# A change to a kernel

A Trainium2 kernel in Tile. Each change is traced through the code before it is run; then its result is given, and at the end why.

## The inputs

From the reference program:

~~~python
D_MODEL = 1024
BATCH = 1
SEQ = 256
DEPTH = 2
HEAD_DIM = 64
ROPE_THETA = 10000.0
NORM_EPS = 1e-6
Q_BLOCK = 128
NEG_INF = -1e30
FORCE_SELECT = 1e9
NSA_HEADS = 8
NSA_KV_GROUPS = 2
NSA_HEADS_PER_GROUP = NSA_HEADS // NSA_KV_GROUPS
NSA_CMP_LEN = 32
NSA_CMP_STRIDE = 16
NSA_SEL_LEN = 64
NSA_SEL_TOPK = 16
NSA_WINDOW = 512
NSA_BRANCHES = 3
MOBA_HEADS = 8
MOBA_BLOCK = 256
MOBA_TOPK = 3
MEM_LEN = 256
MEM_HEADS = 4
RET_HEADS = 4
RET_QK_DIM = D_MODEL // RET_HEADS
RET_V_DIM = 2 * D_MODEL // RET_HEADS
RET_CHUNK = 128
NSA_Q_W = NSA_HEADS * HEAD_DIM
NSA_KV_W = NSA_KV_GROUPS * HEAD_DIM
MOBA_W = MOBA_HEADS * HEAD_DIM
MEM_W = MEM_HEADS * HEAD_DIM
RET_QK_W = RET_HEADS * RET_QK_DIM
RET_V_W = RET_HEADS * RET_V_DIM
EVEN_SPLITS = (NSA_Q_W, NSA_KV_W, NSA_KV_W, NSA_KV_W, NSA_KV_W, NSA_KV_W, NSA_KV_W,
               NSA_BRANCHES * NSA_HEADS, NSA_Q_W,
               MOBA_W, MOBA_W, MOBA_W, MOBA_W,
               MEM_W, MEM_W)
def setup_inputs(seed: int = 0) -> dict:
    key = jax.random.key(seed)
    ks = jax.random.split(key, 24)
    def nrm(k, shape, scale):
        return jax.random.normal(k, shape, jnp.float32) * scale
    def gain(k):
        return 1.0 + nrm(k, (D_MODEL,), 0.02)
    x = nrm(ks[0], (BATCH, SEQ, D_MODEL), 1.0)
    mem = nrm(ks[1], (BATCH, MEM_LEN, D_MODEL), 1.0)
    positions = jnp.broadcast_to(jnp.arange(SEQ, dtype=jnp.int32)[None, :], (BATCH, SEQ))
    cmp_in = NSA_CMP_LEN * HEAD_DIM
    return {
        'x': x,
        'mem': mem,
        'positions': positions,
        'l0_norm_g': gain(ks[2]),
        'l0_w_in': nrm(ks[3], (D_MODEL, EVEN_IN_W), D_MODEL ** -0.5),
        'l0_nsa_gate_b': nrm(ks[4], (NSA_BRANCHES * NSA_HEADS,), 0.1),
        'l0_cmp_pe_k': nrm(ks[5], (NSA_CMP_LEN, HEAD_DIM), 0.1),
        'l0_cmp_w1_k': nrm(ks[6], (NSA_CMP_LEN, HEAD_DIM, HEAD_DIM), cmp_in ** -0.5),
        'l0_cmp_w2_k': nrm(ks[7], (HEAD_DIM, HEAD_DIM), HEAD_DIM ** -0.5),
        'l0_cmp_pe_v': nrm(ks[8], (NSA_CMP_LEN, HEAD_DIM), 0.1),
        'l0_cmp_w1_v': nrm(ks[9], (NSA_CMP_LEN, HEAD_DIM, HEAD_DIM), cmp_in ** -0.5),
        'l0_cmp_w2_v': nrm(ks[10], (HEAD_DIM, HEAD_DIM), HEAD_DIM ** -0.5),
        'l0_w_mem_kv': nrm(ks[11], (D_MODEL, 2 * MEM_W), D_MODEL ** -0.5),
        'l0_w_out': nrm(ks[12], (EVEN_OUT_W, D_MODEL), EVEN_OUT_W ** -0.5),
        'l1_norm_g': gain(ks[13]),
        'l1_w_in': nrm(ks[14], (D_MODEL, ODD_IN_W), D_MODEL ** -0.5),
        'l1_w_mem_kv': nrm(ks[15], (D_MODEL, 2 * MEM_W), D_MODEL ** -0.5),
        'l1_w_out': nrm(ks[16], (ODD_OUT_W, D_MODEL), ODD_OUT_W ** -0.5),
        'mem_norm_g': gain(ks[17]),
        'final_norm_g': gain(ks[18]),
    }
def setup_inputs(seed=0):
    import zlib
    import numpy as np
    out = dict(_drawn_inputs(seed))
    spreads = {}
    factors = {'l0_norm_g': 8.0,
     'l0_nsa_gate_b': 8.0,
     'l0_cmp_pe_k': 8.0,
     'l0_cmp_pe_v': 4.818,
     'l1_norm_g': 2.733,
     'l1_w_mem_kv': 3.138,
     'mem_norm_g': 8.0,
     'final_norm_g': 2.912}
    for name, (base, spread) in spreads.items():
        noise = np.random.default_rng([zlib.crc32(name.encode()), seed]).standard_normal(out[name].shape)
        drawn = base * np.exp(spread * noise) if base else spread * noise
        out[name] = jnp.asarray(drawn.astype(out[name].dtype))
    for name, factor in factors.items():
        out[name] = (out[name] * factor).astype(out[name].dtype)
    return out
~~~

## The kernel

This version passes the check below. Parts that the changes do not touch are left out, as marked.

~~~python
from collections import deque
from contextlib import ExitStack
import numpy as np
import concourse.bass as bass
import concourse.tile as tile
from concourse import mybir
from concourse._compat import with_exitstack
F32 = mybir.dt.float32
F32R = mybir.dt.float32r
I32 = mybir.dt.int32
AF = mybir.ActivationFunctionType
ALU = mybir.AluOpType
AX = mybir.AxisListType
P = 128
T = 256
D = 1024
KT = 8
# ... lines 18 to 31 stand in the diff
LARGE = 20480
C1 = 6.28125
C2 = 0.0019350051879882812
C3 = 2 * np.pi - C1 - C2
C_ID = 0
C_CAUSAL = 128
C_CMP = 512
C_TMASK = 542
# ... lines 40 to 44 left out
V_GATE = 16
V_PEK = 40
V_PEV = 72
V_END = 104
@with_exitstack
def trunk(
# ... lines 51 to 54 left out
    xtok: bass.AP,
# ... lines 56 to 65 left out
    w280: bass.AP,
    wout: bass.AP,
    out: bass.AP,
):
# ... lines 70 to 72 left out
    V, S, G, PE = nc.vector, nc.scalar, nc.gpsimd, nc.tensor
    count, turns = [0], [0]
    early = {}
    def tl(tag, shape, bufs=1, dt=F32):
        if tag in early:
            return early.pop(tag)
        count[0] += 1
        return sb.tile(shape, dt, tag=tag, bufs=bufs, name=f"{tag}_{count[0]}")
    def bank(tag):
        count[0] += 1
        if tag == "s":
            turns[0] += 1
            tag = f"s{turns[0] % 2}"
        return pp.tile([P, 512], F32, tag=tag, bufs=BANKS[tag], name=f"{tag}_{count[0]}")
    def load(t, src):
        nc.sync.dma_start(t, src)
        return t
    def after(ins, *others):
        for other in others:
            tc.add_manual_dep(ins.ins, other.ins.name,
                              mybir.DependencyInfo(mybir.DependencyClass.Sync, mybir.DependencyReason.DATA), reason="pair")
    def side_by_side(todo, *others):
        for i, (out, lhs, rhs, start, stop) in enumerate(todo):
# ... lines 96 to 102 stand in the diff
            pass
    def rsqrt_steps(y, v, n):
        i1 = tl("rs_i", [P, 16], 2, I32)[:, :n]
        t = tl("rs_t", [P, 16], 2)[:, :n]
        V.tensor_scalar(i1, v.bitcast(I32), 1, None, op0=ALU.logical_shift_right)
        V.tensor_scalar(y.bitcast(I32), i1, -1.0, 1597463007.0, op0=ALU.mult, op1=ALU.add)
        for _ in range(3):
            V.tensor_tensor(t, y, y, ALU.mult)
            V.scalar_tensor_tensor(t, t, -0.5, v, op0=ALU.mult, op1=ALU.mult)
            V.scalar_tensor_tensor(y, t, 1.5, y, op0=ALU.add, op1=ALU.mult)
            yield
    def split(raw, cols):
        hi = tl("whi", [P, 1024], NB, F32R)[:, :cols]
        lo = tl("wlo", [P, 1024], NB, F32R)[:, :cols]
# ... lines 117 to 131 stand in the diff
    def finish():
        while halves:
# ... lines 134 to 145 stand in the diff
        for tasks in (first, active):
            for task in list(tasks):
                if next(task, True):
                    tasks.remove(task)
            while tasks is first and waiting and waiting[0][0] <= made:
                first.append(waiting.popleft()[1])
                next(first[-1])
    def is_free(tag):
        return free.get(tag, 0) <= slot[0] and not (crowded and tag == "tr")
    def take(n=1, tags=FREE[:4]):
        while sum(is_free(tag) for tag in tags) < n:
            yield
        got = [tag for tag in tags if is_free(tag)][:n]
        for tag in got:
            free[tag] = 1 << 30
        return got
    def give(*tags):
        for tag in tags:
            free[tag] = slot[0] + 1
    def drive(stage, every=1):
        for i, _ in enumerate(stage):
            if i % every == 0:
                turn()
    def drain(n=0):
        while len(waiting) + len(active) + len(first) > n:
# ... lines 171 to 176 stand in the diff
        made.update(names)
    def mm3(ps, lh, ll, rh, rl, start, stop, shared=False):
        PE.matmul(ps, lh, rh, start=start, stop=False, skip_group_check=shared)
        PE.matmul(ps, lh, rl, start=False, stop=False, skip_group_check=shared)
        return PE.matmul(ps, ll, rh, start=False, stop=stop, skip_group_check=shared)
    def project(lhs, cols=512, tags=("pj", "pj")):
        hi, lo = lhs
        ps = [bank(tag) for tag in tags]
        for k0 in range(0, KT, 2):
            wh, wl = unit()
            for tok in range(2):
                yield
                for j in range(2):
                    kt = k0 + j
                    ts = slice(tok * P, (tok + 1) * P)
                    cs = slice(j * cols, (j + 1) * cols)
                    mm3(ps[tok][:, :cols], hi[:, kt, ts], lo[:, kt, ts], wh[:, cs], wl[:, cs], kt == 0, kt == KT - 1)
                finish()
        return [p[:, :cols] for p in ps]
    def turned_unit(ps, lhs, wh, wl, kts, cts):
        hi, lo = lhs
        for ct in cts:
            for j, kt in enumerate(kts):
# ... lines 200 to 207 stand in the diff
                yield
                turned_unit(ps, lhs, wh, wl, (kt, kt + 1), range(2 * half, 2 * half + 2))
                finish()
        return ps
    def project_mem(lhs):
        hi, lo = lhs
        ps = [bank("pj") for _ in range(2)]
        for k0 in range(0, KT, 2):
            wh, wl = unit()
            yield
            turned_unit(ps, lhs, wh, wl, (k0, k0 + 1), range(2))
            finish()
            yield
            for tok in range(2):
                for j in range(2):
                    kt = k0 + j
                    ts = slice(tok * P, (tok + 1) * P)
                    c = slice(j * 512 + 256, j * 512 + 512)
                    mm3(ps[1][:, tok * T : (tok + 1) * T], hi[:, kt, ts], lo[:, kt, ts], wh[:, c], wl[:, c],
                        kt == 0 and tok == 0, kt == KT - 1, True)
        return ps
    def now(stage):
        while True:
            slot[0] += 1
# ... lines 232 to 235 left out
    def spread(col, dst):
        b = bank("tr")
        for tok in range(2):
            PE.matmul(b[:, tok * P : (tok + 1) * P], col[:, tok : tok + 1].to_broadcast([P, P]), ident,
                      start=True, stop=True)
        V.tensor_copy(dst, b[:, :T])
    def transposes(blocks, tag="t"):
        b = bank(tag)
        for i, a in enumerate(blocks):
            PE.transpose(b[:, i * P : (i + 1) * P], a, ident)
        return b[:, : P * len(blocks)]
    def rotate(ps, cos, sin, heads, half):
        n = heads * 2 * half
        shp = [P, heads, 2, half]
        pv = ps.rearrange("p (h two d) -> p h two d", h=heads, two=2)
        a = tl("rot_a", [P, 512], 2)[:, :n]
        b = tl("rot_b", [P, 512])[:, :n]
        cb = cos.unsqueeze(1).unsqueeze(1).to_broadcast(shp)
        sbr = sin.unsqueeze(1).to_broadcast(shp)
        V.tensor_tensor(a.rearrange("p (h two d) -> p h two d", h=heads, two=2), pv, cb, ALU.mult)
        V.tensor_tensor(b.rearrange("p (h two d) -> p h two d", h=heads, two=2), pv[:, :, ::-1, :], sbr, ALU.mult)
        V.tensor_tensor(a, a, b, ALU.add)
        return a
    def gain_cast(raw, g, hi, k0, kts):
        for kt in kts:
            S.activation(hi[:, kt], raw[:, kt - k0], AF.Copy, scale=g[:, kt : kt + 1])
    def gain_low(raw, g, hi, lo, k0, kts):
        for kt in kts:
            V.scalar_tensor_tensor(lo[:, kt], raw[:, kt - k0], g[:, kt : kt + 1], hi[:, kt].bitcast(F32),
                                   op0=ALU.mult, op1=ALU.subtract)
    seed = tl("seed", [P, 1])
    V.memset(seed, 0.0)
    vect = tl("vec", [P, V_END])
    posi = tl("pos", [P, 2], 1, I32)
    cpak = tl("cst", [P, (LARGE - BASE) // 4])[:, :C_END]
# ... lines 271 to 277 stand in the diff
    xraw, wraw = [], []
    for q in range(4):
        if q % 2 == 0:
            xraw.append(tl("raw", [P, 1024], NRAW).rearrange("p (k t) -> p k t", k=4))
        wraw.append(tl("raw", [P, 1024], NRAW))
    held = {}
    for tag, shape, bufs, dt in (
        ("whi", [P, 1024], NB, F32R), ("wlo", [P, 1024], NB, F32R), ("y", [P, 2, 4, T], 2, F32R), ("pt", [P, 2, 512], 2, F32),
        ("ym", [P, 2, 2, T], 1, F32R), ("s2", [P, 2, T], NS, F32), ("rot_a", [P, 512], 2, F32), ("rot_b", [P, 512], 1, F32),
        ("tmp2", [P, 512], 3, F32), ("yf", [P, T], 2, I32), ("rb", [P, T], 2, F32), ("rbm", [P, T], 1, F32),
        ("ctr", [P, T], 1, F32), ("str", [P, 2, T], 1, F32), ("vcr", [P, 2, 2, 64], 1, F32),
    ):
        held[tag] = tl(tag, shape, bufs, dt)
    early.update(held)
    posr = tl("yf", [P, T], 2, I32)
    with tc.manual_schedule(engines={mybir.EngineType.SP, mybir.EngineType.Activation}):
        nc.scalar.dma_start(vect, vec)
        load(wraw[0][:, 0:512], w512[2][:, 0:512])
        for k in range(2):
            nc.scalar.dma_start(xraw[0][:, k : k + 1], xT[:, k : k + 1])
        load(wraw[0][:, 512:1024], w512[2][:, 512:1024])
        S.activation(seed, seed, AF.Sin)
        for q in range(1, 4):
            load(xraw[q // 2][:, 2 * (q % 2) : 2 * (q % 2) + 2], xT[:, 2 * q : 2 * q + 2])
            load(wraw[q], w512[2 + q // 2][:, (q % 2) * 1024 : (q % 2 + 1) * 1024])
# ... lines 303 to 314 stand in the diff
            gain_low(xraw[q // 2], vect[:, V_G0 : V_G0 + 8], xh, xl, 4 * (q // 2), range(2 * q, 2 * q + 2))
            for j in range(2):
                wh, wl = split(wraw[q][:, j * 512 : (j + 1) * 512], 512)
                kt = 2 * q + j
# ... lines 319 to 326 stand in the diff
        for tok in range(2):
            S.activation(rows[tok], rows[tok], AF.Square, accum_out=ss[:, tok : tok + 1])
            yield
        V.tensor_scalar(ss, ss, 1.0 / width, EPS, op0=ALU.mult, op1=ALU.add)
        yield from rsqrt_steps(rstd, ss, 2)
    names = ["nz", "ksw", "nq", "e0", "m0", "mz", "mq", "mk", "mv", "e1", "m1",
             "rq0", "rk0", "rv0", "rz0", "rv1", "rz1", "rq1", "rk1", "rv2", "rz2", "rv3", "rz3"]
    W = {n: 2 * i for i, n in enumerate(names)}
# ... lines 335 to 407 stand in the diff
        yield
        for i, z in enumerate(zs):
            sz = szT[:, 2 * i : 2 * i + 2]
            V.scalar_tensor_tensor(sz, sz, 1.0, z, op0=ALU.add, op1=ALU.mult)
    def scaled(ps, rb, scale, dst):
        V.scalar_tensor_tensor(dst, ps.rearrange("p (k t) -> p k t", k=2), scale,
                               rb.unsqueeze(1).to_broadcast([P, 2, T]), op0=ALU.mult, op1=ALU.mult)
    szn = tl("v4", [P, 4, T], NV)
    def heads(ps, name, dst):
        for tok in range(2):
# ... lines 418 to 425 stand in the diff
            S.copy(dst[:, :, tok * P : (tok + 1) * P], b.rearrange("p (k t) -> p k t", t=P))
            give(tag)
    SPAN = (slice(0, P), slice(P, 3 * P))
    HALF = (slice(0, T), slice(T, 2 * T))
    def softmax_scale(p, sm, spans, gate, on_scalar):
        V.reciprocal(sm, sm)
        if gate is not None:
            V.tensor_tensor(sm, sm, gate().rearrange("p a h -> p h a"), ALU.mult)
        for hh in range(2):
            for tok, a in enumerate(spans):
                if 2 * hh + tok == on_scalar:
                    S.activation(p[:, hh, a], p[:, hh, a], AF.Copy, scale=sm[:, hh, tok : tok + 1])
                else:
                    V.tensor_scalar(p[:, hh, a], p[:, hh, a], sm[:, hh, tok : tok + 1], None, op0=ALU.mult)
    def couple(jobs, causal, products, close, name, need=None):
        spans, cols, blocks = (SPAN, 384, range(3)) if causal else (HALF, 512, (0, 2, 1, 3))
        tags = yield from take(4, FREE)
        ss, todo = [], []
        for i, (q, k, gate) in enumerate(jobs):
            ss.append([bank(tag) for tag in tags[2 * i : 2 * i + 2]])
            for tok, a in enumerate(spans):
                for hh in range(2):
                    rows = slice(64 * hh, 64 * hh + 64)
                    todo.append((ss[i][hh][:, a], q[rows, tok * P : (tok + 1) * P], k[rows, : a.stop - a.start], True, True))
        side_by_side(todo)
        yield
        ps, ms, ns, pts = [[None] * 2 for _ in range(4)]
        def maxima(i):
# ... lines 454 to 456 left out
            for hh in range(2):
                if causal:
                    for tok, a in enumerate(spans):
                        V.tensor_tensor_reduce(ps[i][:, hh, a], ss[i][hh][:, a],
                                               cpak[:, C_CAUSAL + a.start : C_CAUSAL + a.stop], -1.0, 3e38,
                                               ALU.add, ALU.min, ms[i][:, hh, tok : tok + 1])
                else:
                    V.tensor_reduce(ms[i][:, hh], ss[i][hh].rearrange("p (a k) -> p a k", a=2), AX.X, ALU.max, negate=True)
            if causal:
                give(*tags[2 * i : 2 * i + 2])
        def exponentials(i):
            for hh in range(2):
                for tok, a in enumerate(spans):
                    src = ps[i][:, hh, a] if causal else ss[i][hh][:, a]
                    S.activation(ps[i][:, hh, a], src, AF.Exp, bias=ms[i][:, hh, tok : tok + 1],
                                 scale=-1.0 if causal else 1.0, accum_out=ns[i][:, hh, tok : tok + 1])
            if not causal:
                give(*tags[2 * i : 2 * i + 2])
        def scale(i):
            softmax_scale(ps[i], ns[i], spans, jobs[i][2], 0 if jobs[i][2] is None and causal else 3)
        def turned(i):
            held = yield from take(2, FREE)
            return [(tag, transposes([ps[i][:, hh, b * P : (b + 1) * P] for b in blocks], tag)) for hh, tag in enumerate(held)]
        def copies(i, held):
            pts[i] = tl("pt", [P, 2, 512], 2)
            for hh, (tag, b) in enumerate(held):
                got = S.copy(pts[i][:, hh, :cols], b)
                give(tag)
# ... lines 485 to 490 left out
        while need is not None and "gates" not in made:
            yield
        exponentials(1)
        scale(0)
# ... lines 495 to 497 left out
        scale(1)
# ... lines 499 to 504 left out
        while need is not None and need not in made:
            yield
        tag, = yield from take(1, ("o",))
        o = bank(tag)
        side_by_side(products(o, pts), got)
        made.add(name)
# ... lines 511 to 515 left out
    def gated(o, szT, y, kts):
        n = (kts.stop - kts.start) * T
        yf = tl("tmp2", [P, 512], 3)[:, :n].rearrange("p (k t) -> p k t", t=T)
        V.tensor_tensor(yf, o[:, :n].rearrange("p (k t) -> p k t", t=T), szT[:, kts], ALU.mult)
        give("o")
        yield
        S.copy(y[:, 0, kts], yf)
        yield
        V.tensor_tensor(y[:, 1, kts], yf, y[:, 0, kts].bitcast(F32), ALU.subtract)
    def mem_keys(ps, rstd, rb, kT, v):
        scaled(ps[0], rb, 1.0, kT)
        for tok in range(2):
            S.activation(v[:, tok], ps[1][:, tok * T : (tok + 1) * T], AF.Copy, scale=rstd[:, tok : tok + 1])
    def mem_attention(eqT, kT, v, szT, y, name=None):
        def products(o, pts):
            return [(o[hh * 64 : hh * 64 + 64, pr * T : pr * T + T], v[:, kt, (2 * pr + hh) * 64 : (2 * pr + hh + 1) * 64],
                     pts[pr][:, hh, kt * T : (kt + 1) * T], kt == 0, kt == 1)
                    for pr in range(2) for kt in range(2) for hh in range(2)]
        yield from couple([(eqT[:, pr], kT[:, pr], None) for pr in range(2)], False, products,
                          lambda o: making(gated(o, szT, y, slice(0, 2)), "Ym"), name)
    kT = vsw = qT = gates = kcBD = vcR = pcT = yn = eqT = szm = mh = ml = rstdm = rbm = memk = memv = ym = szb = mq = mk = mvt = yb = k1 = v1m = None
    def sparse_keys(ps):
        nonlocal kT, vsw
# ... lines 539 to 546 stand in the diff
                    yield
                rs.append(rotate(ps[tok][:, :256], tabs["k"][0][:, tok], tabs["k"][1][:, tok], 4, 32))
                S.activation(vsw[:, tok], ps[tok][:, 256:], AF.Copy, scale=rstd0[:, tok : tok + 1])
            give("s0", "s1")
            yield
            yield
            tag, = yield from take()
            b = transposes([rs[tok][:, i * P : (i + 1) * P] for i in range(2) for tok in range(2)], tag)
            yield
            S.copy(kT, b.rearrange("p (k t) -> p k t", k=2))
# ... lines 557 to 564 stand in the diff
        qT = tl("v4", [P, 4, T], NV)
        active.append(making(heads(ps, "q", qT), "qT"))
    def compress():
        nonlocal gates, kcBD, vcR
        ps = yield from project((xh, xl), 280, ("pj", "t"))
        gates = tl("gates", [P, 2, 24])
        kcBD = tl("kcbd", [P, 30])
        G.memset(kcBD, 0.0)
        vcR = tl("vcr", [P, 2, 2, 64])
# ... lines 574 to 608 stand in the diff
            pe = vect[:, (V_PEK, V_PEV)[i] : (V_PEK, V_PEV)[i] + 32].rearrange("p (b l) -> p b l", b=2)
            for l2 in range(2):
                for g in range(2):
                    gs = slice(g * 64, (g + 1) * 64)
                    win = b[gs, i * T + l2 : i * T + T]
                    src = bass.AP(tensor=win.tensor, offset=win.offset, ap=[list(win.ap[0]), [2, 16], [16, 15]])
                    got = V.tensor_tensor(blk[l2 * 64 : (l2 + 1) * 64, :, g, :], src,
# ... lines 616 to 622 stand in the diff
        side_by_side([(hb[64 * i : 64 * i + 64, :30], w1t[i][:, lp], blks[i][:, lp].rearrange("p g n -> p (g n)"),
                       lp == 0, lp == 15) for lp in range(16) for i in range(2)], got)
        yield
        h = tl("hid", [P, 30])
        S.activation(h, hb[:, :30], AF.Exp, scale=-1.0)
        yield
        V.tensor_scalar(h, h, 1.0, None, op0=ALU.add)
        V.reciprocal(h, h)
# ... lines 631 to 634 left out
        PE.matmul(hb[:64, 64:94], w2t[:64, 0:64], h[:64], start=True, stop=True)
        for g in range(2):
            PE.matmul(hb[:, 128 + g * 64 : 192 + g * 64], srep[:, g].rearrange("p a b -> p (a b)"),
                      w2t[64:, 64:128], start=True, stop=True)
        yield
        for g in range(2):
            S.copy(kcBD[g * 64 : (g + 1) * 64, g * 15 : (g + 1) * 15], hb[:64, 64 + g * 15 : 79 + g * 15])
        for a in range(4):
            rows = slice(32 * a, 32 * a + 15)
            S.copy(vcR[rows, a // 2, a % 2], hb[rows, 128 + 64 * (a % 2) : 192 + 64 * (a % 2)])
        give("o")
        while "qT" not in made:
            yield
        yield from compressed_scores()
    def compressed_scores():
        nonlocal pcT
        tag, = yield from take()
        s = bank(tag)
        for tok in range(2):
            for pr in range(4):
                c = (tok * 4 + pr) * 30
                PE.matmul(s[:, c : c + 30], qT[:, pr, tok * P : (tok + 1) * P], kcBD, start=True, stop=True)
        pc = tl("tmp2", [P, 512], 3).rearrange("p (a h n) -> p a h n", a=2, h=8)
        G.memset(pc, 0.0)
        yield
        sc = tl("sc", [P, 2, 8, 15])
        V.tensor_tensor(sc, s[:, :240].rearrange("p (a h n) -> p a h n", a=2, h=8),
                        cpak[:, C_CMP : C_CMP + 30].rearrange("p (a n) -> p a n", a=2).unsqueeze(2)
                        .to_broadcast([P, 2, 8, 15]), ALU.add)
        mx = tl("cmx", [P, 2, 8])
        give(tag)
# ... lines 666 to 668 left out
        S.activation(sc, sc, AF.Exp)
        yield
        V.tensor_reduce(mx, sc, AX.X, ALU.add)
        V.reciprocal(mx, mx)
        V.tensor_tensor(mx, mx, gates[:, :, 0:8], ALU.mult)
# ... lines 674 to 677 left out
        tag, = yield from take()
        b = transposes([pc[:, tok, 4 * u : 4 * u + 4].rearrange("p h n -> p (h n)") for u in range(2) for tok in range(2)], tag)
        yield
        S.copy(pcT.rearrange("p u t -> p (u t)"), b)
        give(tag)
    def sparse_couple(pr):
# ... lines 684 to 691 left out
        yield from couple([(qT[:, pr], kT[:, br - 1], lambda br=br: gates[:, :, br * 8 + 2 * pr : br * 8 + 2 * pr + 2]) for br in (1, 2)],
                          True, products, lambda o: making(gated(o, szn, yn, slice(pr, pr + 1)), *(["Yn"] if pr == 3 else [])), f"yn{pr}", "pcT")
# ... lines 694 to 702 left out
    def memory_rows():
# ... lines 704 to 706 left out
        for q in range(2):
            mraw = load(tl("raw", [P, 1024], NRAW), memT[:, 4 * q : 4 * q + 4].rearrange("p k t -> p (k t)")).rearrange("p (k t) -> p k t", k=4)
            yield
            for half in range(2):
# ... lines 711 to 713 left out
                gain_low(mraw, vect[:, V_GM : V_GM + 8], mh, ml, 4 * q, kts)
    def memory_scale():
        nonlocal rstdm, rbm
        mrow = [load(tl("raw", [P, 1024], NRAW), memtok[:, tok]) for tok in range(2)]
        rstdm = tl("rstdm", [P, 2])
        yield
        yield from row_scale(mrow, rstdm, D)
        yield
        rbm = tl("rbm", [P, T])
        tag, = yield from take()
        b = bank(tag)
        for tok in range(2):
            PE.matmul(b[:, tok * P : (tok + 1) * P], rstdm[:, tok : tok + 1].to_broadcast([P, P]), ident, start=True, stop=True)
        yield
        V.tensor_copy(rbm, b[:, :T])
        give(tag)
    def memory_keys():
        nonlocal memk, memv
        assert {"mh", "rbm"} <= made
        ps = yield from project_mem((mh, ml))
        memk = tl("s2", [P, 2, T], NS)
        memv = tl("s2", [P, 2, T], NS)
        def post():
            mem_keys(ps, rstdm, rbm, memk, memv)
            yield
        active.append(making(post(), "memk"))
    def block_gates():
        nonlocal szb
        ps = yield from project_turned((xh, xl))
        szb = tl("v4", [P, 4, T], NV)
        active.append(making(gate_path(ps, rb0, szb), "szb"))
    def block_queries():
        nonlocal mq
        ps = yield from project((xh, xl))
        mq = tl("v4", [P, 4, T], NV)
        active.append(making(heads(ps, "q", mq), "mq"))
    def block_keys():
        nonlocal mk
        ps = yield from project((xh, xl))
        mk = tl("v4", [P, 4, T], NV)
        active.append(making(heads(ps, "k", mk), "mk"))
    def block_values():
        nonlocal mvt
        ps = yield from project((xh, xl))
        mvt = tl("v4", [P, 2, 512], NV)
        def post():
            for tok in range(2):
                S.activation(mvt[:, tok], ps[tok], AF.Copy, scale=rstd0[:, tok : tok + 1])
            yield
        active.append(making(post(), "mvt"))
    def block_couple(c):
# ... lines 765 to 774 left out
        yield from couple([(mq[:, 2 * c + i], mk[:, 2 * c + i], None) for i in range(2)], True, products,
                          lambda o: making(gated(o, szb, yb, slice(2 * c, 2 * c + 2)), f"Yb{c}"), f"yb{c}")
    def memory_keys1():
        nonlocal k1, v1m
        ps = yield from project_mem((mh, ml))
        k1 = tl("s2", [P, 2, T], NS)
        v1m = tl("s2", [P, 2, T], NS)
        mem_keys(ps, rstdm, rbm, k1, v1m)
    def started(n):
        while len(waiting) > n:
            turn()
# ... lines 786 to 794 stand in the diff
        drive(sparse_queries())
        waiting.append(({"qT", "kT"}, sparse_couple(0)))
        waiting.extend(({f"yn{pr - 1}"}, sparse_couple(pr)) for pr in range(1, 4))
        drive(sparse_gates())
        drive(block_keys())
        drive(block_queries())
        active.append(making(memory_rows(), "mh"))
        drive(block_values())
        active.append(making(memory_scale(), "rbm"))
        drive(block_gates())
        waiting.extend(({"mq", "mk", "mvt", "szb", f"yb{c - 1}" if c else "yn3"}, block_couple(c)) for c in range(2))
        drive(memory_queries())
        crowded = True
        drive(memory_keys())
    def part(acc, tok, c0, n, y, k, wh, wl, start, stop):
        ts = slice(tok * P, (tok + 1) * P)
        mm3(acc[tok][c0 // 512][:, c0 % 512 : c0 % 512 + n], y[:, 0, k, ts], y[:, 1, k, ts], wh[:, c0 : c0 + n],
            wl[:, c0 : c0 + n], start, stop, tok == 1 and c0 >= 512)
    def out_project(ys, last=False):
        acc = [[bank("pj"), bank("pj")], [bank("pj"), bank("tr")]]
        todo = []
        for y, n, first, names in ys:
            for k0 in range(0, n, 2):
                todo.append((y, k0, first + k0 // 2, names[k0 * len(names) // n : max(k0 * len(names) // n + 1, (k0 + 2) * len(names) // n)]))
        total = len(todo)
        kept = []
        for i, (y, k0, idx, needs) in enumerate(todo):
            while not made.issuperset(needs):
                turn()
            for u in range(2):
                wh, wl = unit()
                yield
                finish()
                if i >= total - (2 if last else 1):
                    kept.append((y, k0 + u, wh, wl))
                    continue
                for tok in range(2):
                    if tok:
                        yield
                    for c in range(2):
                        part(acc, tok, c * 512, 512, y, k0 + u, wh, wl, i == 0 and u == 0, False)
        if last:
            rest = bank("s")
            for tok, c0, n in ((0, 0, 512), (0, 512, 512), (1, 0, 512), (1, 512, 512 - CUT), (1, 1024 - CUT, CUT)):
                for j, k in enumerate(kept):
                    dst = [[rest, rest]] * 2 if c0 + CUT == D else acc
                    part(dst, tok, c0, n, *k, c0 + CUT == D and j == 0, j == len(kept) - 1)
            acc.append(rest)
        else:
            for c in range(2):
                for tok in range(2):
                    for j, k in enumerate(kept):
                        part(acc, tok, c * 512, 512, *k, False, j == len(kept) - 1)
        return acc
    x0 = [load(tl("v4", [P, D], NV), xtok[:, tok]) for tok in range(2)]
    g1 = load(tl("v4", [P, D], NV), grow[0:1].to_broadcast([P, D]))
    ym = tl("ym", [P, 2, 2, T], 1, F32R)
    waiting.append(({"eqT", "szm", "memk", "yb1"}, mem_attention(eqT, memk, memv, szm, ym)))
    acc = None
    def first_out():
        nonlocal acc
# ... lines 856 to 862 stand in the diff
    rstd1 = tl("rstd1", [P, 2])
    rb1 = tl("rb", [P, T], 2)
    for c in range(2):
        for tok in range(2):
            ts = slice(tok * P, (tok + 1) * P)
            cc = slice(c * 512, (c + 1) * 512)
            V.tensor_tensor(x0[tok][:, cc], acc[tok][c], x0[tok][:, cc], ALU.add)
            xg = tl("tmp2", [P, 512], 3)
            V.tensor_tensor(xg, x0[tok][:, cc], g1[:, cc], ALU.mult)
            b = transposes([xg[:, i * P : (i + 1) * P] for i in range(4)], "tsso"[2 * c + tok]).rearrange("p (k t) -> p k t", t=P)
            ks = slice(4 * c, 4 * c + 4)
            S.copy(x1h[:, ks, ts], b)
            V.tensor_tensor(x1l[:, ks, ts], b, x1h[:, ks, ts].bitcast(F32), ALU.subtract)
    for c in range(2):
        for tok in range(2):
            junk = tl("rot_b", [P, 512])
            S.activation(junk, x0[tok][:, c * 512 : (c + 1) * 512], AF.Square, accum_out=ss1[:, tok, c : c + 1])
    v1 = tl("v1", [P, 2])
    V.tensor_tensor(v1, ss1[:, :, 0], ss1[:, :, 1], ALU.add)
    V.tensor_scalar(v1, v1, 1.0 / D, EPS, op0=ALU.mult, op1=ALU.add)
    rsqrt(rstd1, v1, 2)
    spread(rstd1, rb1)
    ctr = tl("ctr", [P, T])
    str_ = tl("str", [P, 2, T])
    V.tensor_tensor(ctr, cs[:, 64:], rb1, ALU.mult)
    V.scalar_tensor_tensor(str_[:, 0], sn[:, 64:], -1.0, rb1, op0=ALU.mult, op1=ALU.mult)
    V.tensor_tensor(str_[:, 1], sn[:, 64:], rb1, ALU.mult)
    now(memory_keys1())
    eqT1 = szm1 = None
    def memory_queries1():
        nonlocal eqT1, szm1
        ps_e = yield from project_turned((x1h, x1l))
# ... lines 895 to 897 left out
        now(gate_path(ps_e[1:], rb1, szm1))
# ... lines 899 to 901 left out
    def ret_qk(name):
        both = tl("v4", [P, 2, 2, T], NV)
        ps = now(project_turned((x1h, x1l)))
        for i in range(2):
# ... lines 906 to 909 left out
            V.tensor_tensor(both[:, i], both[:, i], b, ALU.add)
        return [both[:, i] for i in range(2)]
    def ret_head(h, q, k, vh, vl, sz, y):
        dec = load(tl("tmp2", [P, 512], 3)[:, :384], decay[h])
        s = bank("s")
        for d in range(2):
            PE.matmul(s[:, 0:T], k[:, d, 0:P], q[:, d], start=d == 0, stop=d == 1)
        for d in range(2):
            PE.matmul(s[:, T : T + P], k[:, d, P:T], q[:, d, P:T], start=d == 0, stop=d == 1)
# ... lines 919 to 922 left out
        S.copy(sh, sd)
        V.tensor_tensor(sl, sd, sh.bitcast(F32), ALU.subtract)
        for tok in range(2):
            o = bank("os"[tok])
            for j in range(tok + 1):
                cc = slice((0, P, T)[tok + j], (0, P, T)[tok + j] + P)
                mm3(o, sh[:, cc], sl[:, cc], vh[:, j], vl[:, j], j == 0, j == tok)
            st6 = tl("bn6", [P, 6], 2)
            mv = tl("bn2", [P, 2], 2)
            rs = tl("bnr", [P, 2], 2)
# ... lines 933 to 949 left out
        ps = now(project((x1h, x1l)))
        vh = tl("v4", [P, 2, 512], NV, F32R)
        vl = tl("v4", [P, 2, 512], NV, F32R)
        for tok in range(2):
# ... lines 954 to 956 left out
        ps = now(project((x1h, x1l)))
        sz = tl("v4", [P, 2, 512], NV)
        for tok in range(2):
# ... lines 960 to 976 left out
    def gather(tok, n):
        ss = sums[tok]
# ... lines 979 to 992 left out
    with tc.manual_schedule(engines={mybir.EngineType.DVE, mybir.EngineType.Activation}):
# ... lines 994 to 1012 left out
    for tok in range(2):
# ... lines 1014 to 1028 left out
def _arrays(a):
# ... lines 1030 to 1060 left out
    w280 = chunk(w0, np.concatenate([ar(512, 256), gcols]))
# ... lines 1062 to 1077 left out
def kernel(**inputs):
# ... lines 1079 to 1082 left out
    for name, v in _arrays(inputs).items():
        v = np.ascontiguousarray(v)
        arrays["in_" + name] = v
        args.append(nc.dram_tensor("in_" + name, v.shape, mybir.dt.from_np(v.dtype), kind="ExternalInput").ap())
    args.append(nc.dram_tensor("out_y", (T, D), F32, kind="ExternalOutput").ap())
# ... lines 1088 to 1091 left out
~~~

## The check

Each version is built for the chip and then run in the instruction-level simulator with its race detector on. The run must end, and the outputs must be finite and agree with the reference within bounds. A version can fail by a data race, a semaphore race, a deadlock, NaN or inf, wrong values, a read of memory that it has not written, or a refusal by the build. The simulator fills memory that was never written with NaN and refuses most reads of bytes that still belong to an earlier tile. Tile gives a tile its slot at its first write; tiles of one tag take their slots in the order in which the code first writes them, while other ready work may be reordered; a deadlock over slots is found when the kernel is built. The race detector takes semaphore waits and drains, with what follows from them, as order. Queue order serves between TensorE's matmuls and transposes, except in the row-tile case below; on another engine it does not order a compute instruction's write after an earlier compute instruction's read, whatever the distance. It also counts as data races, when nothing orders them, two engines on one PSUM bank and 32-partition quadrant, reads included; two matmuls from different row tiles of one tiling mode into one bank and quadrant; and two Pool instructions in which different Q7 cores both read or both write the same 16 partitions, the cores being counted from each operand's start partition. A wait on an engine's compute instruction covers its earlier compute instructions. Most reads of SBUF or PSUM bytes last written under another tensor's name are refused, padding included.

## Change 1, to the kernel above

~~~diff
--- before.py
+++ after.py
@@ -18,14 +18,17 @@
 EPS = 1e-6
 NV = 9
 NB = 4
-MANUAL = {mybir.EngineType.DVE, mybir.EngineType.Activation, mybir.EngineType.PE}
+MANUAL = {mybir.EngineType.DVE, mybir.EngineType.Activation, mybir.EngineType.PE, mybir.EngineType.Pool, mybir.EngineType.SP}
 AHEAD = 2
+DEPTH = 4
+HP = 2
 NRAW = 6
 NS = 8
 CUT = 256
 BANKS = {"pj": 3, "tr": 1, "t": 1, "s0": 1, "s1": 1, "o": 1}
 FREE = ("s0", "s1", "t", "tr", "o")
 NEG = -1e30
+AT = {"sum": 4, "spread": 9, "sin": 5, "ret": 3, "rsin": 10, "nsa": 10, "cmp": 13, "blk": 18, "hid": 22, "q": 17}
 MAGIC = 12582912.0
 PI_LO = 3.1415925
 BASE = 16512 + 32 + 416 + 32
@@ -96,7 +99,7 @@
             ins = PE.matmul(out, lhs, rhs, start=start, stop=stop)
             if i == 0:
                 after(ins, *others)
-            else:
+            elif not strict:
                 tc.keep_in_program_order(ins)
     def rsqrt(y, v, n):
         for _ in rsqrt_steps(y, v, n):
@@ -117,15 +120,19 @@
         S.copy(hi, raw)
         V.tensor_tensor(lo, raw, hi.bitcast(F32), ALU.subtract)
         return hi, lo
-    coming, ready, halves = deque(), deque(), deque()
+    coming, raws, ready, halves = deque(), deque(), deque(), deque()
+    def feed():
+        while coming and len(raws) < DEPTH:
+            src, cols = coming.popleft()
+            raws.append(load(tl("raw", [P, 1024], NRAW)[:, :cols], src))
     def fetch():
-        src, cols = coming.popleft()
-        raw = ahead.pop(0) if ahead else load(tl("raw", [P, 1024], NRAW)[:, :cols], src)
-        if len(coming) < 2:
+        feed()
+        raw = raws.popleft()
+        if len(coming) + len(raws) < 2:
             hi, lo = [tl("v4", [P, 1024], NV, F32R) for _ in range(2)]
         else:
-            hi = tl("whi", [P, 1024], NB, F32R)[:, :cols]
-            lo = tl("wlo", [P, 1024], NB, F32R)[:, :cols]
+            hi = tl("whi", [P, 1024], NB, F32R)[:, : raw.shape[1]]
+            lo = tl("wlo", [P, 1024], NB, F32R)[:, : raw.shape[1]]
         S.copy(hi, raw)
         halves.append((lo, raw, hi))
         ready.append((hi, lo))
@@ -134,12 +141,13 @@
             lo, raw, hi = halves.popleft()
             V.tensor_tensor(lo, raw, hi.bitcast(F32), ALU.subtract)
     def unit():
-        while coming and len(ready) <= AHEAD + (len(coming) <= 2):
+        while (coming or raws) and len(ready) <= AHEAD + (len(coming) + len(raws) <= 2):
             fetch()
+        feed()
         if len(ready) <= len(halves):
             finish()
         return ready.popleft()
-    crowded = False
+    strict = crowded = False
     waiting, first, active, made, slot, free = deque(), [], [], set(), [0], {}
     def turn():
         slot[0] += 1
@@ -171,6 +179,9 @@
             turn()
     def pause(n):
         for _ in range(n):
+            yield
+    def until(n):
+        while slot[0] < n:
             yield
     def making(task, *names):
         yield from task
@@ -200,8 +211,8 @@
                 c = slice(j * 512 + ct * P, j * 512 + ct * P + P)
                 mm3(ps[ct // 2][:, (ct % 2) * T : (ct % 2 + 1) * T], wh[:, c], wl[:, c], hi[:, kt], lo[:, kt],
                     kt == 0 and ct % 2 == 0, kt == KT - 1, True)
-    def project_turned(lhs):
-        ps = [bank("pj") for _ in range(2)]
+    def project_turned(lhs, tags=("pj", "pj")):
+        ps = [bank(tag) for tag in tags]
         for kt in range(0, KT, 2):
             wh, wl = unit()
             for half in range(2):
@@ -271,7 +282,9 @@
     warm = tl("p", [P, 2, 512], 2)[:, 0]
     G.memset(warm, 0.0)
     ident = cpak[:, C_ID : C_ID + P]
-    xrow = [tl("v4", [P, D], NV) for _ in range(2)]
+    squares = [tl("v4", [P, 2, 512], NV) for _ in range(2)]
+    ones = tl("ones", [P, 1])
+    V.memset(ones, 1.0)
     xh = tl("big", [P, KT, T], 4, F32R)
     xl = tl("big", [P, KT, T], 4, F32R)
     ps_k = [bank(f"s{tok}") for tok in range(2)]
@@ -303,12 +316,13 @@
         load(cpak, cst)
         load(posi, pos)
         load(posr, posrow.to_broadcast([P, T]))
-        ahead = [load(tl("raw", [P, 1024], NRAW)[:, :560], w280[u // 2][:, u % 2 * 560 : u % 2 * 560 + 560]) for u in range(4)]
-        for tok in range(2):
-            load(xrow[tok], xtok[:, tok])
+        for u in range(4):
+            raws.append(load(tl("raw", [P, 1024], NRAW)[:, :560], w280[u // 2][:, u % 2 * 560 : u % 2 * 560 + 560]))
     wb = bank("t")
     for _ in range(6):
         PE.matmul(wb[:, :256], warm[:, 0:P], warm[:, :256], start=True, stop=True)
+    def square(q):
+        S.activation(squares[q // 2][:, q % 2], xraw[q // 2][:, 2 * (q % 2) : 2 * (q % 2) + 2].rearrange("p k t -> p (k t)"), AF.Square)
     with tc.manual_schedule(engines=MANUAL):
         for q in range(4):
             gain_cast(xraw[q // 2], vect[:, V_G0 : V_G0 + 8], xh, 4 * (q // 2), range(2 * q, 2 * q + 2))
@@ -319,8 +333,9 @@
                 for tok in range(2):
                     ts = slice(tok * P, (tok + 1) * P)
                     mm3(ps_k[tok], xh[:, kt, ts], xl[:, kt, ts], wh, wl, kt == 0, kt == KT - 1)
+            if q:
+                square(q - 1)
     rstd0 = tl("rstd0", [P, 2])
-    rq0 = tl("rq0", [P, 2])
     rb0 = tl("rb", [P, T], 2)
     def row_scale(rows, rstd, width):
         ss = tl("ss", [P, 2], 2)
@@ -335,73 +350,90 @@
     def stream(*what):
         for w in what:
             for u in range(4):
-                if w == "280":
-                    coming.append((w280[u // 2][:, (u % 2) * 560 : (u % 2) * 560 + 560], 560))
-                elif isinstance(w, int):
+                if isinstance(w, int):
                     if u < 2:
                         coming.append((wout[w][:, u * 1024 : u * 1024 + 1024], 1024))
                 else:
                     coming.append((w512[W[w] + u // 2][:, (u % 2) * 1024 : (u % 2) * 1024 + 1024], 1024))
-    stream("280", "nq", "nz", "mk", "mq", "mv", "mz", "e0", "m0", 1, 2, 3, 4, 0, "m1", "e1", "rq0", "rk0", "rv0", "rz0", "rv1",
+    stream("nq", "nz", "mk", "mq", "mv", "mz", "e0", "m0", 1, 2, 3, 4, 0, "m1", "e1", "rq0", "rk0", "rv0", "rz0", "rv1",
            "rz1", "rq1", "rk1", "rv2", "rz2", "rv3", "rz3", 5, 6, 7, 8, 9, 10, 11, 12, 13)
     ang = tl("tmp2", [P, 512], 3)[:, :320]
     kk = tl("tmp2", [P, 512], 3)[:, :320]
     sn = tl("trig", [P, 320], 2)
     cs = tl("trig", [P, 320], 2)
     posf = tl("posf", [P, 2])
+    turns_of = tl("rbm", [P, T])
     tabs = {}
     for name in "qk":
         tabs[name] = (tl("ct" + name, [P, 2, 32]), tl("st" + name, [P, 2, 2, 32]))
     def angles(E, cols):
         E.tensor_scalar(kk[:, cols], ang[:, cols], float(1 / (2 * np.pi)), MAGIC, op0=ALU.mult, op1=ALU.add)
         E.tensor_scalar(kk[:, cols], kk[:, cols], -MAGIC, None, op0=ALU.add)
+        yield
         for c in (C1, C2, C3):
-            E.scalar_tensor_tensor(ang[:, cols], kk[:, cols], -float(c), ang[:, cols], op0=ALU.mult, op1=ALU.add)
+            if E is V:
+                E.scalar_tensor_tensor(ang[:, cols], kk[:, cols], -float(c), ang[:, cols], op0=ALU.mult, op1=ALU.add)
+            else:
+                E.tensor_scalar(turns_of, kk[:, cols], -float(c), None, op0=ALU.mult)
+                E.tensor_tensor(ang[:, cols], turns_of, ang[:, cols], ALU.add)
         E.tensor_scalar(ang[:, cols], ang[:, cols], PI_LO, -PI_LO, op0=ALU.min, op1=ALU.max)
+        yield from until(AT["sin"] if E is V else AT["rsin"])
+        S.activation(sn[:, cols], ang[:, cols], AF.Sin)
+        S.activation(cs[:, cols], ang[:, cols], AF.Sin, scale=0.5)
+        yield
+        S.activation(cs[:, cols], cs[:, cols], AF.Square)
+        S.activation(cs[:, cols], cs[:, cols], AF.Copy, scale=-2.0, bias=1.0)
     def tables():
         V.tensor_copy(posf, posi)
         for tok in range(2):
             V.tensor_scalar(ang[:, 32 * tok : 32 * tok + 32], cpak[:, C_FREQ : C_FREQ + 32], posf[:, tok : tok + 1], None,
                             op0=ALU.mult)
-        angles(V, slice(0, 64))
+        yield from angles(V, slice(0, 64))
+        made.add("trig")
+    def tables1():
+        yield from until(AT["ret"])
         G.tensor_copy(kk[:, 64:], posr)
         G.tensor_scalar(ang[:, 64:], kk[:, 64:], cpak[:, C_RFREQ : C_RFREQ + 1], None, op0=ALU.mult)
-        angles(V, slice(64, 320))
-        yield
-        yield
-        S.activation(sn, ang, AF.Sin)
-        S.activation(cs, ang, AF.Sin, scale=0.5)
-        yield
-        S.activation(cs, cs, AF.Square)
-        S.activation(cs, cs, AF.Copy, scale=-2.0, bias=1.0)
+        yield from angles(G, slice(64, 320))
     def norms():
-        yield from row_scale(xrow, rstd0, D)
-        V.tensor_scalar(rq0, rstd0, 0.125, None, op0=ALU.mult)
-        yield from pause(3)
+        sq = squares[0][:, 0]
+        for part in (squares[0][:, 1], squares[1][:, 0], squares[1][:, 1]):
+            G.tensor_tensor(sq, sq, part, ALU.add)
+        G.tensor_tensor(sq[:, :T], sq[:, :T], sq[:, T:], ALU.add)
+        yield from until(AT["sum"])
         tag, = yield from take()
         b = bank(tag)
         for tok in range(2):
+            PE.matmul(b[:, 256 + tok : 257 + tok], sq[:, tok * P : (tok + 1) * P], ones, start=True, stop=True)
+        yield
+        ss = tl("ss", [P, 2], 2)
+        V.tensor_scalar(ss, b[:, 256:258], 1.0 / D, EPS, op0=ALU.mult, op1=ALU.add)
+        yield from rsqrt_steps(rstd0, ss, 2)
+        yield from until(AT["spread"])
+        for tok in range(2):
             PE.matmul(b[:, tok * P : (tok + 1) * P], rstd0[:, tok : tok + 1].to_broadcast([P, P]), ident, start=True, stop=True)
         while "trig" not in made:
             yield
-        for name, rs in (("k", rstd0), ("q", rq0)):
-            ct, st = tabs[name]
-            for tok in range(2):
-                r = rs[:, tok : tok + 1]
-                V.tensor_scalar(ct[:, tok], cs[:, 32 * tok : 32 * tok + 32], r, None, op0=ALU.mult)
-                V.tensor_scalar(st[:, tok, 0], sn[:, 32 * tok : 32 * tok + 32], r, -1.0, op0=ALU.mult, op1=ALU.mult)
-                V.tensor_scalar(st[:, tok, 1], sn[:, 32 * tok : 32 * tok + 32], r, None, op0=ALU.mult)
-            made.add("tab" + name)
-            yield
-            if name == "k":
-                V.tensor_copy(rb0, b[:, :T])
-                give(tag)
-    def gate_path(ps, rb, szT):
+        (ck, sk), (cq, sq) = tabs["k"], tabs["q"]
+        for tok in range(2):
+            r = rstd0[:, tok : tok + 1]
+            S.activation(ck[:, tok], cs[:, 32 * tok : 32 * tok + 32], AF.Copy, scale=r)
+            S.activation(sk[:, tok, 1], sn[:, 32 * tok : 32 * tok + 32], AF.Copy, scale=r)
+        S.activation(sk[:, :, 0], sk[:, :, 1], AF.Copy, scale=-1.0)
+        made.add("tabk")
+        yield
+        S.copy(rb0, b[:, :T])
+        give(tag)
+        S.activation(cq, ck, AF.Copy, scale=0.125)
+        S.activation(sq, sk, AF.Copy, scale=0.125)
+        made.add("tabq")
+    def gate_path(ps, rb, szT, tags=()):
         zs = []
         for i, p in enumerate(ps):
             zs.append(tl("tmp2", [P, 512], 3).rearrange("p (k t) -> p k t", k=2))
             V.scalar_tensor_tensor(zs[i], p.rearrange("p (k t) -> p k t", k=2), 0.5,
                                    rb.unsqueeze(1).to_broadcast([P, 2, T]), op0=ALU.mult, op1=ALU.mult)
+        give(*tags)
         yield
         for i, z in enumerate(zs):
             S.activation(szT[:, 2 * i : 2 * i + 2], z, AF.Tanh)
@@ -418,8 +450,7 @@
             while "tab" + name not in made:
                 yield
             r = rotate(ps[tok], tabs[name][0][:, tok], tabs[name][1][:, tok], 8, 32)
-            yield
-            yield
+            yield from pause(HP)
             tag, = yield from take()
             b = transposes([r[:, i * P : (i + 1) * P] for i in range(4)], tag)
             yield
@@ -539,8 +570,7 @@
         kT = tl("s2", [P, 2, T], NS)
         vsw = tl("s2", [P, 2, T], NS)
         def post():
-            while "tabq" not in made:
-                yield
+            yield from until(AT["nsa"])
             rs = []
             for tok in range(2):
                 if tok:
@@ -557,8 +587,9 @@
             give(tag)
         active.append(making(post(), "kT", "vsw"))
     def sparse_gates():
-        ps = yield from project_turned((xh, xl))
-        active.append(gate_path(ps, rb0, szn))
+        tags = yield from take(2)
+        ps = yield from project_turned((xh, xl), tags)
+        active.append(gate_path(ps, rb0, szn, tags))
     def sparse_queries():
         nonlocal qT
         ps = yield from project((xh, xl))
@@ -574,35 +605,34 @@
         G.memset(vcR, 0.0)
         active.append(making(compressed(ps), "pcT"))
     def compressed(ps):
+        yield from until(AT["cmp"])
+        yield from take(1, ("o",))
+        b = bank("o")
+        rs = []
+        for tok in range(2):
+            rs.append(rotate(ps[tok][:, :128], tabs["k"][0][:, tok], tabs["k"][1][:, tok], 2, 32))
+            V.scalar_tensor_tensor(gates[:, tok], ps[tok][:, 256:280], rstd0[:, tok : tok + 1],
+                                   vect[:, V_GATE : V_GATE + 24], op0=ALU.mult, op1=ALU.add)
+        vct = tl("tmp2", [P, 512], 3)
+        for tok in range(2):
+            S.activation(vct[:, tok * P : (tok + 1) * P], ps[tok][:, 128:256], AF.Copy, scale=rstd0[:, tok : tok + 1])
+        give("t")
+        yield
+        S.activation(gates, gates, AF.Exp, scale=-1.0)
+        yield
+        yield
+        for tok in range(2):
+            PE.transpose(b[:, tok * P : (tok + 1) * P], rs[tok], ident)
+            PE.transpose(b[:, T + tok * P : T + (tok + 1) * P], vct[:, tok * P : (tok + 1) * P], ident)
+        yield
+        V.tensor_scalar(gates, gates, 1.0, None, op0=ALU.add)
+        V.reciprocal(gates, gates)
+        made.add("gates")
+        yield from until(AT["blk"])
         w1t = [load(tl("v4", [P, 16, 64], NV), w1[i]) for i in range(2)]
         w2t = tl("yf", [P, T], 2)[:, :P]
         for i in range(2):
             load(w2t[64 * i : 64 * i + 64], w2)
-        while "tabq" not in made:
-            yield
-        yield from pause(2)
-        yield from take(1, ("o",))
-        b = bank("o")
-        rs = []
-        for tok in range(2):
-            rs.append(rotate(ps[tok][:, :128], tabs["k"][0][:, tok], tabs["k"][1][:, tok], 2, 32))
-            V.scalar_tensor_tensor(gates[:, tok], ps[tok][:, 256:280], rstd0[:, tok : tok + 1],
-                                   vect[:, V_GATE : V_GATE + 24], op0=ALU.mult, op1=ALU.add)
-        vct = tl("tmp2", [P, 512], 3)
-        for tok in range(2):
-            S.activation(vct[:, tok * P : (tok + 1) * P], ps[tok][:, 128:256], AF.Copy, scale=rstd0[:, tok : tok + 1])
-        give("t")
-        yield
-        S.activation(gates, gates, AF.Exp, scale=-1.0)
-        yield
-        yield
-        for tok in range(2):
-            PE.transpose(b[:, tok * P : (tok + 1) * P], rs[tok], ident)
-            PE.transpose(b[:, T + tok * P : T + (tok + 1) * P], vct[:, tok * P : (tok + 1) * P], ident)
-        yield
-        V.tensor_scalar(gates, gates, 1.0, None, op0=ALU.add)
-        V.reciprocal(gates, gates)
-        made.add("gates")
         blks = []
         for i in range(2):
             blk = tl("tmp2", [P, 512], 3)[:, :480].rearrange("p (a g n) -> p a g n", a=16, g=2)
@@ -616,7 +646,7 @@
                                           pe[gs, l2].unsqueeze(2).to_broadcast([64, 16, 15]), ALU.add)
             blks.append(blk)
             yield
-        yield from pause(2)
+        yield from until(AT["hid"])
         srep = tl("yf", [P, T], 2)[64:].rearrange("p (g a n) -> p g a n", g=2, a=4)
         G.memset(srep, 0.0)
         hb = bank("o")
@@ -786,9 +816,11 @@
     while len(ready) < 4:
         fetch()
         finish()
+    strict = True
     with tc.manual_schedule(engines=MANUAL):
-        active.append(making(tables(), "trig"))
+        active.append(tables())
         active.append(norms())
+        active.append(tables1())
         free["t"] = free["s0"] = free["s1"] = 1 << 30
         sparse_keys(ps_k)
         drive(compress())
@@ -856,7 +888,7 @@
         acc = yield from out_project([(yn, 4, 1, ("Yn",)), (yb, 4, 3, ("Yb0", "Yb1")), (ym, 2, 0, ("Ym",))])
     with tc.manual_schedule(engines=MANUAL):
         drive(first_out())
-    crowded = False
+    strict = crowded = False
     x1h = tl("big", [P, KT, T], 4, F32R)
     x1l = tl("big", [P, KT, T], 4, F32R)
     ss1 = tl("ss1", [P, 2, 2])
~~~

### Trace

1. Diff in order.
 - Constants: `MANUAL` gains Pool and SP. `DEPTH`, `HP` and the table `AT` are new.
 - `side_by_side`: `keep_in_program_order` is skipped when `strict`.
 - `raws`/`feed`: loads run up to 4 ahead on tag "raw". `fetch` and `unit` count `len(coming) + len(raws)`.
 - `until(n)` waits on `slot[0]`. `project_turned` takes bank tags.
 - `xrow` (two "v4" tiles loaded by DMA) is replaced by `squares` (two "v4" tiles [P,2,512]). `ones` is added.
 - The w280 loads go into `raws`, and the `xrow` loads are removed.
 - `square(q)` is defined and called in the q loop. `rq0` is removed.
 - `stream` drops "280". `angles` becomes a generator with a Pool form that uses `turns_of` (tag "rbm"). `tables1` is split off.
 - `norms` sums `squares` on Pool, multiplies with `ones`, and builds the tables on ScalarE.
 - `gate_path` gives tags. `heads` pauses `HP`. The post of `sparse_keys` waits on `AT["nsa"]`.
 - `sparse_gates` takes two banks.
 - `compressed` is reordered, with the `w1` and `w2` loads after `until(AT["blk"])`.
 - `strict` is set and cleared around the main schedule.

2. `strict`. Is it bound before `side_by_side` reads it? `strict = crowded = False` stands in `trunk`, and the calls come later from `couple` and `compress`, so the closure finds it. With PE in `MANUAL`, the issue order is already the code order. Row tiles for hh 0 and 1 go to `ss[i][hh]`, which are different banks. Nothing opens here.

3. `feed` and the six "raw" slots. At a first yield of `project`, one tile sits in `halves` and four in `raws`, five live. `memory_rows` adds one, making six. `memory_scale` adds two: tiles a (in `halves`), b, c, d, e, mrow0, mrow1, making seven. The load of mrow1 needs a released. The last reader of a is the subtraction in `finish()`, written after this turn and before the next.
 The Square on mrow0 comes only in the following turn, since `memory_scale` yields first. So ScalarE is not blocked ahead of what frees a, and for its data V's subtraction needs only the earlier `S.copy(hi, raw)`. The next `unit` loads f: b, c, d, e, mrow1 and f make six, with mrow0 freed by its Square. No cycle is found at this site.

4. Start-up. `xraw` (2) and `wraw` (4) fill six slots. The four w280 loads wait for their readers, as the `ahead` loads did. `square` adds readers of `xraw` on ScalarE, and none of those waits for a w280 load. `raw.shape[1]` is 560 for these, matching the old `cols`.

5. Shape of `square`. Source: `xraw[q // 2][:, 2*(q%2) : +2]`, which is 2 by 256 = 512 elements. Destination: `squares[q // 2][:, q % 2]`, 512 elements. The layout is (k, t) with t of 256. Shapes agree.

6. Who writes each quarter of `squares`? The loop is `for q in range(4)` with `if q: square(q - 1)`:
 - q = 0: no call.
 - q = 1: `square(0)` writes `squares[0][:, 0]`.
 - q = 2: `square(1)` writes `squares[0][:, 1]`.
 - q = 3: `square(2)` writes `squares[1][:, 0]`.
 After the loop come `rstd0 = tl("rstd0", ...)` and `rb0`. No `square(3)` follows.

7. Could `square(3)` stand elsewhere? The name is new in this diff, so parts that the diff does not touch cannot call it. The other candidates are the hunk before the main schedule (`while len(ready) < 4: fetch() finish()`, then `strict = True`, then `active.append(tables())` and so on) and the body of `norms`. Neither calls it. Quarter `squares[1][:, 1]`, the 512 columns for kt 6 and 7, has no writer.

8. Is it read? `for part in (squares[0][:, 1], squares[1][:, 0], squares[1][:, 1]): G.tensor_tensor(sq, sq, part, ALU.add)`. The third trip reads all 128 partitions of the unwritten quarter. `norms` is always appended to `active`, and its first step runs these adds with no condition.

9. What do those bytes hold? The two `squares` tiles are the first "v4" tiles that the code writes: the old `xrow` loads are gone, and `x0`, `szn`, `w1t` and `qT` come later. The slot is fresh, so the quarter was never written by anything and the simulator has NaN there. The sum would carry it through the `ones` matmul into `ss`, `rstd0`, both tables and `rb0`. The first event is the read of unwritten memory itself.

10. Rest of `norms`. Pool operands `sq` and `part` are SBUF, which is legal. The matmul gives [128,1] from `sq[:, tok*P...]` and `ones`, at columns 256 and 257 of the bank. V reads them before the spread matmuls write columns 0 to 255 with start=True. Clearing flags leaves data alone, as the Trainium skill's PSUM page says, and V's read precedes the spread through `rstd0`. ScalarE later reads `b[:, :T]` in `S.copy(rb0, ...)`, a tracked dependence.

11. Pool `angles`. `turns_of` is [P,256] and `cols` is 64:320, 256 wide, so they match. It avoids the three-operand form on Pool. The "rbm" tile is taken out of `early`, and `memory_scale` allocates a later one after the last use. `posr` is in "yf" and is read by `tables1` at slot 3, long before `w2t` at slot 18. `S.activation(cs, ..., AF.Sin, scale=0.5)` reads the clamped `ang`. No fault here.

12. `sparse_gates` takes two free tags and returns them in `gate_path` after both V reads. In `compressed`, `blks` still follow the transposes, and `w1t` is loaded before the first hidden matmul.

13. Weighing. The missing fourth square is certain on every schedule and is met early, in the first step of `norms`. The slot and ordering questions closed at the places traced. The forecast is a read of memory that was never written. If the simulator reported only the value, NaN would be the visible form.

Verdict before the run: it reads memory that it has not written, or goes out of bounds (chance of passing: 4 in 100).

### Result

The version read memory that it had not written, or went out of bounds.

~~~text
RuntimeError: Attempt to read data for sbuf tensor v4_7_69 (id: 12) accessed memory that's uninitialized
~~~

## Trying a fix

Step 6 of the trace found it: no call writes `squares[1][:, 1]`. The message's `v4_7_69` fits `squares[1]`, the seventh tile counted in the printed code. `square(3)` must follow the loop, still under manual scheduling, before `norms` reads the quarter on Pool.

~~~diff
--- before.py
+++ after.py
@@ -336,4 +336,5 @@
             if q:
                 square(q - 1)
+        square(3)
     rstd0 = tl("rstd0", [P, 2])
     rb0 = tl("rb", [P, T], 2)
~~~

All four quarters, and so all 1024 columns of D, are then squared before Pool sums them. The new read of `xraw[1]` needs only its finished load, so the later `raw` loads wait for it without a cycle. No tile is added and the space total stays. A later fault in the Pool angles, the longer manual schedule or the moved loads could still have been hidden, but none shows in the printed lines. Chance of passing: 90 in 100.

The patched version passed the check.

The pass confirms that the missing fourth square was the fault, and no second one showed; the patched version was not run on a chip. The patch cures it and gives up nothing of the change. The cause's "must follow the loop, still under manual scheduling" is too strong: the call could also stand in the trip for q = 3, after that quarter's load, and Tile tracks the write and the read outside a manual schedule too.

## Why change 1 failed

The check decides the case: it refuses this Pool read of memory that was never written, whatever the bytes would be. Before the change the row sums came from `xrow`, and each of its two tiles was filled whole by one DMA, so no piece could lack a writer.

A chip would be harmed too (not run): the add would take whatever bytes lie there. Even zeros would leave kt 6 and 7, 256 of the 1024 features, out of the sum of squares, so `rstd0` would be wrong.

The trace in hindsight. The forecast was right. Steps 6 to 8 decided it: three calls of `square`, four quarters read. The loop trips, the 512 elements per quarter and the tile order in step 9 hold on a recount.

Step 2 is false in a detail: "the calls come later from `couple` and `compress`". The second caller is `compressed`, whose `hb` matmuls go through `side_by_side`; the step tested only the `ss` banks.

Step 7 rested partly on left-out lines, but soundly, since `square` is a new name. The result settles the doubt about an unseen writer. The pass of the patched version found no deadlock over the raw slots of steps 3 and 4, with the fourth square now among the readers of `xraw`.

To carry over. When a tile is filled piece by piece, list each piece that the consumer reads and find the write that fills it. A loop whose call is shifted by one (`if q: square(q - 1)`) leaves the last piece to a call outside that pattern.
